# A change to a kernel

A Trainium2 kernel in raw Bass. Each change is traced through the code before it is run; then its result is given, and at the end why.

## The inputs

From the reference program:

~~~python
D_MODEL = 1024
BATCH = 1
SEQ = 1024
DEPTH = 1
HEAD_DIM = 64
N_ATT_HEADS = 6
N_KV_GROUPS = 2
ATT_WIDTH = N_ATT_HEADS * HEAD_DIM
KV_WIDTH = N_KV_GROUPS * HEAD_DIM
N_IDX_HEADS = 8
IDX_DIM = 32
TOPK_MAX = 256
Q_BLOCK = 128
CONV_CHANNELS = 384
SHORT_CONV_K = 3
N_CROSS_HEADS = 4
CROSS_WIDTH = N_CROSS_HEADS * HEAD_DIM
MEM_LEN = 256
N_BRANCHES = 3
D_FF = 2816
FFN_CONV_K = 3
ROPE_THETA = 500000.0
ROPE_FRACTION = 4
NORM_EPS = 1e-6
PROJ_SIZES = (ATT_WIDTH, KV_WIDTH, KV_WIDTH, N_IDX_HEADS * IDX_DIM, IDX_DIM, N_IDX_HEADS,
              3 * CONV_CHANNELS, CROSS_WIDTH, N_BRANCHES * D_MODEL)
PROJ_WIDTH = sum(PROJ_SIZES)
N_MIXERS = 2
N_MEM = 256
MEM_HEADS = 4
MEM_HD = 64
SB_HEADS = 12
SB_HD = 64
SB_BLOCK = 128
HG_HEADS = 6
HG_DK = 128
HG_DV = 128
HG_CHUNK = 64
D_FF_2 = 4 * D_MODEL
D_MIX = SB_HEADS * SB_HD + MEM_HEADS * MEM_HD
SB_PROJ = 3 * SB_HEADS * SB_HD + MEM_HEADS * MEM_HD
N_LAYERS_A = (DEPTH + N_MIXERS - 1) // N_MIXERS
LN_EPS = 1e-5
def setup_inputs(seed=0):
    out = dict(first_inputs(seed))
    for name, value in second_inputs(seed + 1).items():
        if name != "x":
            out[name + "_2"] = value
    return out
def setup_inputs(seed=0):
    import zlib
    import numpy as np
    out = dict(_drawn_inputs(seed))
    spreads = {}
    factors = {'b_gate': 8.0, 'g_mem': 8.0, 'g_ffn': 4.074, 'g_final': 2.702, 'ln_ffn_b_2': 2.782}
    for name, (base, spread) in spreads.items():
        noise = np.random.default_rng([zlib.crc32(name.encode()), seed]).standard_normal(out[name].shape)
        drawn = base * np.exp(spread * noise) if base else spread * noise
        out[name] = __import__('jax').numpy.asarray(drawn.astype(out[name].dtype))
    for name, factor in factors.items():
        out[name] = (out[name] * factor).astype(out[name].dtype)
    return out
~~~

## The kernel

This version passes the check below. Parts that the changes do not touch are left out, as marked.

~~~python
from contextlib import ExitStack
import numpy as np
import concourse.bass as bass
from concourse import mybir
F32 = mybir.dt.float32
F32R = mybir.dt.float32r
ACT = mybir.ActivationFunctionType
ALU = mybir.AluOpType
AX = mybir.AxisListType
P = 128
S = 1024
D = 1024
KB = D // P
TB = S // P
MEM = 256
# ... lines 16 to 24 left out
EPS_RMS, EPS_LN = 1e-6, 1e-5
ALPHA = 2.0 ** 0.25
SCALE = HD ** -0.5
# ... lines 28 to 78 left out
    first, last = DSA_X0[s - 2] - 1, DSA_X0[s - 1] - 2
    return first + (last - first) * j // (REP - 1)
LOGITS_AT = {}
for _n in range(REP * DSA_LEAD, REP * DSA_STEPS):
    LOGITS_AT.setdefault(logits_at(_n // REP, _n % REP), []).append(_n)
# ... lines 84 to 90 stand in the diff
    return [(r + a * half, r + (1 - a) * half, half) for r in range(0, rows, step) for a in range(2)]
# ... lines 92 to 132 left out
def cols(h):
    return slice(0, S) if h is None else slice(512 * h, 512 * h + 512)
# ... lines 135 to 137 left out
def squares_before(norm, k=0, h=None):
    return sum(len(pieces(n)) for n in range(1, norm)) + (place(norm, k, h) if k else 0)
def added_before(norm, k=0, h=None):
    return (sum(1 <= p[0] < KB - 2 for n in range(1, norm) for p in pieces(n))
            + (sum(1 <= p[0] < KB - 2 for p in pieces(norm)[:place(norm, k, h)]) if k else 0))
def summed_before(norm, k=0, h=None):
    return added_before(norm, k, h) - added_before(3)
def halves_before(norm, k=0):
# ... lines 146 to 160 left out
def build(nc, io, out):
    with ExitStack() as ctx:
        base = (nc.sbuf_base + 31) // 32 * 32
        def at(name, shape, dtype, kib):
            return nc.alloc_sbuf_tensor_at(name, shape, dtype, offset=base + int(kib * 1024))
        def sem(name):
            return ctx.enter_context(nc.semaphore(name))
        def pair(name):
            return [sem(f"{name}{s}") for s in range(2)]
        raw = at("raw", [P, RAW, D], F32, 0)
        w_hi = at("w_hi", [P, 2, D], F32R, 8)
        w_lo = at("w_lo", [P, 2, D], F32R, 16)
        a_hi = at("a_hi", [P, KB, S], F32R, 24)
# ... lines 174 to 180 stand in the diff
        zero = at("zero", [P, 8], F32, 111.75)
# ... lines 182 to 191 left out
        x_squares = at("x_squares", [P, KB, 512], F32, Y0 + 74)
        mem_squares = at("mem_squares", [P, KB, MEM], F32, Y0 + 90)
        m_hi = at("m_hi", [P, KB, MEM], F32R, Y0 + 74)
        m_lo = at("m_lo", [P, KB, MEM], F32R, Y0 + 82)
# ... lines 196 to 198 left out
        km_f = at("km_f", [P, 2, MEM], F32, Y0 + 94)
        vm_f = at("vm_f", [P, 2, MEM], F32, Y0 + 96)
        vm_t = at("vm_t", [P, 2, MEM], F32, Y0 + 90)
        m_in = at("m_in", [P, KB, MEM], F32, Y0 + 98)
# ... lines 203 to 216 left out
        x_res = at("x_res", [P, KB, S], F32, Y0)
# ... lines 218 to 241 left out
        t3_lo, t3_low_end = at("t3_lo", [P, 3, 512], F32R, Y0 + 32), at("t3_low_end", [P, 512], F32R, 105)
# ... lines 243 to 253 stand in the diff
        std, rstd = tiny[:, 32:40], tiny[:, 40:48]
        best = tiny[:, 48:96].rearrange("p (b e) -> p b e", e=8)
        taps_act, taps_dve = tiny[:, 96:96 + 6 * FG], tiny[:, 128:128 + 6 * FG]
        wi_f = tiny[:, 160:160 + TB * IDX_H].rearrange("p (i h) -> p i h", h=IDX_H)
        dense = ctx.enter_context(nc.psum_tensor("dense", [P, 2, S], F32))
        side = ctx.enter_context(nc.psum_tensor("side", [P, 2, S], F32))
# ... lines 260 to 264 left out
        x_loaded = [[sem(f"x_loaded{h}{c}") for c in range(4)] for h in range(2)]
# ... lines 266 to 279 stand in the diff
        y2_low = sem("y2_split_by_pool")
# ... lines 281 to 388 left out
        def _(sp):
            sp.dma_start(small[:, :], io["small"]).then_inc(consts_in, 16)
            for name in tuple(MATRICES)[:2]:
                sp.dma_start(mats[name][:, :], io[name]).then_inc(consts_in, 16)
# ... lines 393 to 398 left out
            for name in tuple(MATRICES)[2:]:
                sp.dma_start(mats[name][:, :], io[name]).then_inc(tables_in, 16)
# ... lines 401 to 410 left out
            for h in range(2):
                for k in range(KB):
                    sp.wait_ge(shifted, KB * (2 + h) + k + 1)
                    sp.dma_start(out[:, k, cols(h)], x_res[:, k, cols(h)]).then_inc(out_stored, 16)
# ... lines 415 to 417 left out
        def _(pool):
            def split(t, r, loads):
                pool.wait_ge(weights_loaded[r], loads)
                pool.tensor_tensor(w_hi[:, r % 2, :], raw[:, r, :], zero[:, 0:1].broadcast_to([P, D]), ALU.add).then_inc(weights_rounded, 1)
# ... lines 422 to 497 left out
            def pair_pieces(f):
# ... lines 499 to 507 left out
                pool.tensor_tensor(f_sum[:, :], w21, w22, ALU.add).then_inc(w_combined, 1)
# ... lines 509 to 546 left out
            def weight_pieces(i, c):
# ... lines 548 to 556 left out
                pool.tensor_tensor(w_sum, w21, w22, ALU.add).then_inc(w_combined, 1)
# ... lines 558 to 570 left out
            def weight_group(i):
# ... lines 572 to 584 left out
                for n in range(1, KB // 2):
# ... lines 586 to 589 left out
                    pool.tensor_tensor(w_hi[:, r, :], raw[:, r, :], zero[:, 0:1].broadcast_to([P, D]), ALU.add).then_inc(weights_rounded, 1)
# ... lines 591 to 598 left out
        def _(pe):
# ... lines 600 to 647 left out
            def first_two(t, u, ready, sums=None, spread=None, sums_at=2, spread_at=6, lag=4):
# ... lines 649 to 664 left out
                for m in range(2):
                    for b in range(KB):
                        if m == 0:
# ... lines 668 to 705 stand in the diff
                    pe.wait_ge(weights_split, t + m + 1)
# ... lines 707 to 712 left out
                half_product(t + 1, half_bank(norm, KB - 1, 1), a_hi, a_lo, 1, 0, KB, KB).then_inc(tile_done, 1)
# ... lines 714 to 724 stand in the diff
            for t in range(T_KI, T_MEM):
# ... lines 726 to 730 left out
                if t == 2:
# ... lines 732 to 736 left out
                    pe.wait_ge(mem_scaled, KB)
                    emptied(pe, T_KI)
                    for b in range(TB):
                        last = pe.matmul(side[:, 0, b * IDX_H:b * IDX_H + IDX_H], T[:, 0, b * P:b * P + P],
                                         small[:, SMALL["pick_wi"]:SMALL["pick_wi"] + IDX_H], start=True, stop=True,
                                         skip_group_check=True)
                    last.then_inc(wi_turned, 1)
            def memory_block(t, b):
# ... lines 745 to 748 left out
                last = product(t % 2, halves(dense, t % 2, MEM if own else S), m_hi if own else a_hi, m_lo if own else a_lo,
# ... lines 750 to 1064 left out
            def scores(n):
# ... lines 1066 to 1078 left out
                pe.matmul(z, qs_lo[:, s, q], ks[:, s, k], start=False, stop=True, skip_group_check=True).then_inc(z_ready, 1)
# ... lines 1080 to 1088 left out
            def values(u):
# ... lines 1090 to 1099 left out
                pe.matmul(o, sv[:, head % 3, kb, :], wt_lo[:, u % 2, c0:512], start=False, stop=group_end(u) is not None,
                          skip_group_check=True).then_inc(pv_done, 1)
# ... lines 1102 to 1226 left out
        def _(act):
            met_n = [0]
            def square(norm, k, h, u):
# ... lines 1230 to 1232 left out
                act.activation(T[:, k % 2 if k else 3, cols(h)], x_res[:, k, cols(h)], ACT.Square).then_inc(squares, 1)
            def round_first(t):
                act.wait_ge(tile_done, t - 1)
                act.wait_ge(weights_loaded[t % RAW], 16 * (t // RAW) + 16)
# ... lines 1237 to 1250 stand in the diff
            def normed_high(k, h):
                act.wait_ge(scaled, KB * (2 + h) + k + 1)
                act.activation(a_hi[:, k, cols(h)], normed(k, h), ACT.Copy).then_inc(parts["h2"][0], 1)
            def shift(norm, k, h, bias, which):
                act.wait_ge(scaled, KB * (2 * norm + h) + k + 1)
                act.activation(x_res[:, k, cols(h)], third(k)[:, cols(h)], ACT.Identity, bias=par(bias, k)).then_inc(shifted, 1)
                if which is not None:
                    act.drain()
                    act.activation(a_hi[:, k, cols(h)], x_res[:, k, cols(h)], ACT.Copy).then_inc(parts[which][0], 1)
            act.wait_ge(consts_in, CONSTS)
            def square_input(k, h):
                act.wait_ge(x_loaded[h][k // 2], 16)
                act.activation(x_squares[:, k, :] if h else T[:, k // 2, cols(k % 2)], x_in[:, k, cols(h)], ACT.Square
                               ).then_inc(x_squared, 1)
            for k in range(KB):
                square_input(k, 0)
# ... lines 1267 to 1279 stand in the diff
            for k in range(KB):
                act.activation(mem_squares[:, k, :], m_in[:, k, :], ACT.Square).then_inc(mem_squared, 1)
            def swap_rows(t):
                act.drain()
                for to, at_row, rows in swaps(t):
                    act.dma_start(T[to:to + rows, 3 - t % 2, :], T[at_row:at_row + rows, t % 2, :]).then_inc(swapped[t % 2], 16)
# ... lines 1286 to 1296 left out
            for t in range(T_KI, T_MEM):
# ... lines 1298 to 1300 left out
                act.activation(T[:, t % 2, :], dense[:, t % 2, :], ACT.Copy).then_inc(sums_free[t % 2], 1)
# ... lines 1302 to 1309 stand in the diff
                    swap_rows(t)
                if 2 <= t < T_K + 2:
                    stack_high(t - 2)
            def memory_copy(t, u, n, qc):
                act.wait_ge(tile_done, t + 1)
                dst, width = (km_f[:, n, :], MEM) if n < 2 else (vm_t[:, n - 2, :], MEM) if n < 4 else (qc[:, n - 4, :], S)
# ... lines 1316 to 1329 left out
            def second_exponentials(n):
# ... lines 1331 to 1333 left out
                for q in range(4):
                    e = 4 * (n % 2) + q
                    last = act.activation(T[:, n % 2, q * MEM:q * MEM + MEM], side[:, 0, q * MEM:q * MEM + MEM],
                                          ACT.Exp, bias=neg_max[:, e:e + 1], scale=SCALE,
                                          accum_out=row_sum[:, e:e + 1])
# ... lines 1339 to 1395 left out
            def round_queries(s):
# ... lines 1397 to 1399 left out
                act.activation(qq[group_rows(g), s % DSA_QUERIES, :, :], q_f[group_rows(g), :, i * P:i * P + P], ACT.Copy,
                               scale=-SCALE).then_inc(q_high, 1)
# ... lines 1402 to 1432 left out
            def exponentials(n):
                e = n % 8
                act.wait_ge(d_least, n + 1)
                act.activation(strip_of(n), strip_of(n), ACT.Exp, bias=row_least[:, e:e + 1], scale=-1.0,
                               accum_out=row_sum[:, e:e + 1]).then_inc(d_exp, 1)
# ... lines 1438 to 1466 left out
            for j in range(KB):
# ... lines 1468 to 1471 left out
                if j in (KB // 2 - 2, KB - 2):
                    half = slice(0, KB // 2) if j < KB // 2 else slice(KB // 2, KB)
                    act.dma_start(x_res[:, half, :], io["x_t"][:, half, :]).then_inc(x_back, 16)
            for k in range(KB - 2):
                square(1, k, None, T_WO)
# ... lines 1477 to 1483 stand in the diff
                if k == 3:
                    round_first(T_FF + 1)
                if k == 4:
# ... lines 1487 to 1493 stand in the diff
                for c in range(2):
# ... lines 1495 to 1498 left out
                    act.activation(T[:, slot, :], dense[:, t % 2, :], ACT.Copy, scale=tap(f, c, 0)).then_inc(tap_ready, 1)
# ... lines 1500 to 1534 left out
            def gate_tap(f, h):
# ... lines 1536 to 1538 left out
                act.activation(T[:, 2, cols(h)], T[:, 0, cols(h)], ACT.Copy, scale=tap(f, 0, 0)).then_inc(tap_ready, 1)
            def value_tap(f, h):
                act.wait_ge(product_ready, f)
                if h:
                    act.wait_ge(quad_taken, 3 * (f - FF_PLAIN) + 2)
                    act.activation(T[:, 3, cols(1)], T[:, 1, cols(1)], ACT.Copy, scale=tap(f, 1, 0)).then_inc(tap_ready, 1)
# ... lines 1545 to 1602 left out
            memory_copy(T_KV2, U_KV2, 0, None)
# ... lines 1604 to 1611 stand in the diff
            memory_copy(T_KV2 + 2, U_KV2 + 2, 2, None)
            for h in range(2):
                for k in range(KB):
                    high(2, k, h, x_res[:, k, :], "x2")
# ... lines 1616 to 1620 left out
            act.dma_start(spill_x, x_res[:, :, :]).then_inc(x_spilled, 16)
            def take_q(p, half, heads=range(2)):
# ... lines 1623 to 1627 left out
                for e in heads:
                    if 2 * p + e >= 3:
                        act.wait_ge(z_ready, HEAD_STEPS * (2 * p + e - 2))
                    for d in range(2):
                        last = act.activation(qs_hi[HD * d:HD * d + HD, (2 * p + e) % 3, x], src[HD * e:HD * e + HD, :], ACT.Copy,
                                              scale=SCALE)
# ... lines 1634 to 1666 left out
            for n in range(STICK_STEPS + PV_LAG + 1):
# ... lines 1668 to 1672 left out
                if n == STICK_STEPS:
                    act.dma_start(x_res[:, 0:2, :], spill_x[:, 0:2, :]).then_inc(x_returned[0], 16)
                    act.dma_start(x_res[:, 2:KB, :], spill_x[:, 2:KB, :]).then_inc(x_returned[1], 16)
# ... lines 1676 to 1710 left out
                square(3, k, None, U_OUT2)
# ... lines 1712 to 1718 stand in the diff
                if k == 3:
                    round_first(T_FF2 + 1)
                if k == 4:
# ... lines 1722 to 1728 stand in the diff
                for f in range(FG):
# ... lines 1730 to 1805 left out
            for k in range(KB // 2, KB):
# ... lines 1807 to 1813 stand in the diff
                if k == 2:
# ... lines 1815 to 1822 stand in the diff
            act.wait_ge(out_stored, 2 * KB * 16)
            meet(act, "act", met_n)
        @block.vector
        def _(dve):
            met_n = [0]
            def add_square(norm, k, h):
# ... lines 1829 to 1832 left out
                dve.tensor_tensor(T[:, 3, c], T[:, 3, c], T[:, k % 2, c], ALU.add).then_inc(added, 1)
            def add_residual(norm, k, h, u):
# ... lines 1835 to 1838 left out
                if k > 1:
# ... lines 1840 to 1866 stand in the diff
                dve.reciprocal(rstd[:, b], std[:, b]).then_inc(rstd_ready, 1)
            def scale_part(norm, k, h, src, dst, gain, used=None):
                c = cols(h)
                if k == 0:
                    dve.wait_ge(spread_ready, 2 * norm + h + 1)
                if used is not None and k >= 3:
                    dve.wait_ge(used, k - 2 + KB * h)
                dve.scalar_tensor_tensor(dst[:, c], src[:, c], par(gain, k), side[:, 0 if norm >= 3 else 1, c], ALU.mult, ALU.mult
                                         ).then_inc(scaled, 1)
            def low_part(k, h, src, which):
                c = cols(h)
# ... lines 1878 to 1884 stand in the diff
                if k >= 3:
                    dve.wait_ge(shifted, KB * (2 * (norm - 3) + h) + k - 2)
                scale_part(norm, k, h, x_res[:, k, :], third(k), gain)
# ... lines 1888 to 1890 left out
            def scale_input(k, h):
# ... lines 1892 to 1905 stand in the diff
                scale_input(k, 1)
                if k:
                    low_part(k - 1, 1, x_in[:, k - 1, :], "h")
# ... lines 1909 to 1925 stand in the diff
                                         ).then_inc(mem_scaled, 1)
# ... lines 1927 to 1930 left out
            def rotate(t, dst, rows=P):
                tab, r, c, other = 0 if t < T_K else 2, slice(0, rows), t % 2, 3 - t % 2
                dve.wait_ge(swapped[c], 16 * sum(len(swaps(u)) for u in range(c, t + 1, 2)))
                dve.tensor_tensor(T[r, other, :], T[r, other, :], rope_tab[r, tab + 1, :], ALU.mult)
                dve.tensor_tensor(dst, T[r, c, :], rope_tab[r, tab, :], ALU.mult)
                dve.drain()
                return dve.tensor_tensor(dst, dst, T[r, other, :], ALU.add)
# ... lines 1938 to 1950 left out
            dve.tensor_copy(tiny[:, 160:160 + TB * IDX_H], side[:, 0, 0:TB * IDX_H])
# ... lines 1952 to 1960 left out
            for n in range(IDX_STEPS):
# ... lines 1962 to 1965 left out
                if h == 0:
                    dve.tensor_scalar(sc, T[:, n % 2, 0:w], wi_f[:, i, h:h + 1], None, ALU.mult).then_inc(rel_used, 1)
# ... lines 1968 to 1974 left out
                dve.tensor_tensor(score[:, e - P:e], score[:, e - P:e], mats["causal_q"][:, :],
                                  ALU.add if i >= TOPK // P else ALU.subtract)
# ... lines 1977 to 2005 left out
            def memory_max(n):
# ... lines 2007 to 2010 left out
                dve.tensor_scalar(neg_max[:, e:e + 4], row_max[:, e:e + 4], -SCALE, None, ALU.mult).then_inc(lg_max, 1)
# ... lines 2012 to 2086 left out
            def gate_blocks(i):
                for j in range(2):
# ... lines 2089 to 2095 left out
                    dve.tensor_tensor(g1, dense[:, (t + 3) % 2, :], g1, ALU.mult).then_inc(sums_free[(t + 3) % 2], 1)
                    dve.wait_ge(tile_done, i * 8 + (t + 4))
                    dve.tensor_tensor(g2, side[:, j, :], g2, ALU.mult).then_inc(branch_free[j], 1)
                    dve.drain()
                    dve.tensor_tensor(g1, g1, g2, ALU.add).then_inc(part_ready, 1)
# ... lines 2101 to 2103 left out
            def mask(n):
# ... lines 2105 to 2113 left out
                dve.tensor_tensor_reduce(out=strip_of(n), in0=side[:, n % 2, 0:P * (i + 1)], in1=sc, scale=1.0, scalar=-TAKEN,
                                         op0=ALU.add, op1=ALU.min, accum_out=row_least[:, e:e + 1]).then_inc(d_least, 1)
            def normalise(n):
# ... lines 2117 to 2120 left out
                dve.tensor_scalar(strip_of(n), strip_of(n), inv_sum[:, e:e + 1], None, ALU.mult).then_inc(d_probs, 1)
# ... lines 2122 to 2151 left out
            def evict_half(norm, k, h, u, add):
                c = cols(h)
                if h is None:
                    add(k, c, dense[:, u % 2, :]).then_inc(sums_free[u % 2], 1)
# ... lines 2156 to 2158 left out
                add(k, c, half_bank(norm, k, h)).then_inc(half_evicted if h == 0 else sums_free[u % 2], 1)
            def add_out(k, h):
# ... lines 2161 to 2164 left out
                evict_half(1, k, h, T_WO + k, lambda k, c, src: dve.tensor_tensor(x_res[:, k, c], x_res[:, k, c], src, ALU.add))
# ... lines 2166 to 2172 left out
            def scale_normed(k, h):
                if k == 0:
                    dve.wait_ge(spread_ready, 2 + h + 1)
                dve.scalar_tensor_tensor(normed(k, h), x_res[:, k, cols(h)], par("g_ffn", k), side[:, 1, cols(h)], ALU.mult, ALU.mult
                                         ).then_inc(scaled, 1)
            def normed_low(k, h):
# ... lines 2179 to 2185 stand in the diff
                scale_normed(k, 0)
                if k:
# ... lines 2188 to 2194 stand in the diff
                scale_normed(k, 1)
# ... lines 2196 to 2198 left out
            def down(i, t0, u0, per, n0, behind=None, scale=1.0, tiles=KB):
                for n in range(tiles):
# ... lines 2201 to 2205 left out
                    if scale == 1.0:
                        dve.tensor_tensor(x_res[:, n, :], x_res[:, n, :], dense[:, u % 2, :], ALU.add
                                          ).then_inc(sums_free[u % 2], 1)
                    else:
                        dve.scalar_tensor_tensor(x_res[:, n, :], x_res[:, n, :], scale, dense[:, u % 2, :], ALU.mult, ALU.add
# ... lines 2211 to 2213 left out
            def plain_taps(f, branches=range(2)):
                for c in branches:
                    u, slot = up_at(f) + c, 2 * (f % 2) + c
                    dve.wait_ge(tap_ready, 2 * f + c + 1)
                    for d in (1, 2):
                        last = dve.scalar_tensor_tensor(T[:, slot, d:S], dense[:, u % 2, 0:S - d], tap(f, c, d), T[:, slot, d:S],
                                                        ALU.mult, ALU.add)
# ... lines 2221 to 2224 left out
            def inner_product(f, g, v):
                dve.wait_ge(acted, f + 1)
                dve.tensor_tensor(g, g, v, ALU.mult).then_inc(product_ready, 1)
# ... lines 2228 to 2230 left out
            def take_down(g, n):
# ... lines 2232 to 2236 left out
                dve.tensor_tensor(x_res[:, n, :], x_res[:, n, :], dense[:, u % 2, :], ALU.add).then_inc(sums_free[u % 2], 1)
            def pair_heads(f):
# ... lines 2239 to 2242 left out
                dve.tensor_tensor(T[:, 0, 0:512], quad_bank(1), part_copies[:, 0, :], ALU.add).then_inc(quad_taken, 1)
# ... lines 2244 to 2250 left out
                dve.tensor_tensor(T[:, 1, 512:S], own, part_copies[:, 2, :], ALU.add).then_inc(quad_taken, 1)
                dve.wait_ge(piece_done, 6 * k + 6)
                dve.tensor_tensor(T[:, 0, 512:S], quad_bank(2), part_copies[:, 1, :], ALU.add).then_inc(quad_taken, 1)
# ... lines 2254 to 2325 left out
            for n in range(KB):
                take_down(DOWNS - 1, n)
# ... lines 2328 to 2335 stand in the diff
                    scale_part(2, k, h, x_res[:, k, :], x_res[:, k, :], "g_final")
                    if k:
                        low_part(k - 1, h, x_res[:, k - 1, :], "x2")
                low_part(KB - 1, h, x_res[:, KB - 1, :], "x2")
            def take_q(p, half, heads=range(2)):
                src, x = project_bank(p, 0, half), slice(512 * half, 512 * half + 512)
                dve.wait_ge(q_rounded, 2 * p + half + 1)
                for e in heads:
                    r, s = slice(HD * e, HD * e + HD), (2 * p + e) % 3
                    for d in range(2):
                        last = dve.scalar_tensor_tensor(qs_lo[HD * d:HD * d + HD, s, x], src[r, :], SCALE,
                                                        qs_hi[r, s, x].bitcast(F32), ALU.mult, ALU.subtract)
# ... lines 2348 to 2382 left out
            for n in range(STICK_STEPS + PV_LAG + 1):
                e = n - PV_LAG - 1
                if e >= 0 and group_end(e) is not None:
                    head, th = group_end(e) // 2, group_end(e) % 2
                    dve.wait_ge(low_ready, group_end(e) + 1)
                    dve.tensor_tensor(y2_f[HD * (head % 2):HD * (head % 2) + HD, head // 2, 512 * th:512 * th + 512],
                                      out_bank(th)[0:HD, :], out_low[:, th, :], ALU.add).then_inc(y_copied, 1)
                if n < STICK_STEPS:
# ... lines 2391 to 2395 left out
                    dve.tensor_tensor_scan(strip[:, 0:width][:, ::-1], strip[:, 0:width][:, ::-1],
                                           zero[:, 0:1].broadcast_to([P, width]), before[:, 0:1] if kind == 2 else 1.0,
                                           ALU.mult, ALU.add).then_inc(scanned, 1)
# ... lines 2399 to 2420 left out
            def add_mixed(k, h):
# ... lines 2422 to 2425 left out
                evict_half(3, k, h, U_OUT2 + k, lambda k, c, src: dve.scalar_tensor_tensor(
                    x_res[:, k, c], x_res[:, k, c], ALPHA, src, ALU.mult, ALU.add))
# ... lines 2428 to 2432 left out
                    add_square(3, k - 1, None)
# ... lines 2434 to 2440 stand in the diff
                centre(3, k, 0)
            add_mixed(KB - 2, 1)
            for k in range(KB):
# ... lines 2444 to 2446 left out
                if k:
# ... lines 2448 to 2454 stand in the diff
            centre(3, 1, 1)
            for k in range(KB):
# ... lines 2457 to 2459 left out
                if k:
                    low_part(k - 1, 1, x_res[:, k - 1, :], "x3")
            low_part(KB - 1, 1, x_res[:, KB - 1, :], "x3")
            quads = [x_res[:, 4 * n:4 * n + 4, cols(h)] for n in range(2) for h in range(2)]
# ... lines 2464 to 2491 left out
            def sevenths(i, behind=None):
                for c in range(2):
                    pair = c - 2 + SEVENTHS
                    dve.wait_ge(parts["hidden2"][1], i * 8 + (4 * c - 4))
                    for n, (f, half) in enumerate(QUADS):
# ... lines 2497 to 2505 left out
                        dve.scalar_tensor_tensor(place, place, 0.0, place, ALU.max, ALU.mult).then_inc(squared, 1)
# ... lines 2507 to 2511 left out
            def squared_relu(i):
                for f in range(FG):
# ... lines 2514 to 2519 left out
                    dve.tensor_tensor(T[:, f, :], dense[:, u % 2, :], T[:, f, :], ALU.mult).then_inc(squared, 1)
# ... lines 2521 to 2534 left out
            def add_down(k, h):
# ... lines 2536 to 2538 left out
                evict_half(4, k, h, U_LAST + k, lambda k, c, src: dve.tensor_tensor(x_res[:, k, c], x_res[:, k, c], src, ALU.add))
# ... lines 2540 to 2542 left out
            for k in range(KB // 2, KB):
                add_down(k, 0)
# ... lines 2545 to 2551 stand in the diff
            add_down(KB // 2 + 1, 1)
# ... lines 2553 to 2557 left out
            for k in range(KB):
                scale_centred(4, k, 0, "ln2_g")
                if k == 1:
                    add_down(KB - 1, 1)
# ... lines 2562 to 2568 stand in the diff
                centre(4, k, 1)
# ... lines 2570 to 2574 left out
def blocks_of(w, rows, cols):
    return np.stack([w[r][:, cols] for r in rows], axis=1)
def pack(x):
    tiles = np.zeros((TILES, P, KB, P), np.float32)
    n = [0]
    def put(*parts):
        at = 0
        for w, rows, cols in parts:
            b = blocks_of(w, rows, cols)
            tiles[n[0], :, at:at + b.shape[1], :b.shape[2]] = b
            at += b.shape[1]
# ... lines 2586 to 2588 left out
    full = rows(*range(KB))
    w = x["w_in"][0]
    off = np.cumsum([0, 384, 128, 128, 256, 32, 8, CONV, CONV, CONV, 256])
    o_q, o_k, o_v, o_qi, o_ki, _, o_bg, o_cg, o_u, o_qc, o_gate = off
    def cols(o, j=0):
        return slice(o + P * j, o + P * j + P)
# ... lines 2595 to 2620 left out
    for f in range(FB):
        assert n[0] == up_at(f)
        put((x["w_up"][0], full, cols(0, f)))
        put((x["w_up"][0], full, cols(FF, f)))
# ... lines 2625 to 2627 left out
    for j in range(4):
        put((x["w_mem_kv_2"][0], full, cols(0, j)))
    w = x["w_in_sb_2"][0]
    o_k, o_v, o_qc = SB_H * HD, 2 * SB_H * HD, 3 * SB_H * HD
    for j in range(2):
        put((w, full, cols(o_qc, j)))
    for j in range(SB_H // 2):
        for o in (0, o_k, o_v):
            put((w, full, cols(o, j)))
    for j in range(KB):
        put((x["w_out_2"][0], full, cols(0, j)))
    for f0 in range(0, FB2, FG):
        group = range(f0, f0 + FG)
        for f in group:
            put((x["w_up_2"][0], full, cols(0, f)))
        for j in range(0, KB, 2):
            put((x["w_down_2"][0], rows(*group), cols(0, j)), (x["w_down_2"][0], rows(*group), cols(0, j + 1)))
    assert n[0] == TILES
# ... lines 2646 to 2652 stand in the diff
    for n, half in ((0, 4), (2, 8)):
        freq = np.float32(500000.0) ** (-np.arange(half, dtype=np.float32) / np.float32(half))
        ang = np.arange(S, dtype=np.float32)[:, None] * freq.astype(np.float32)[None, :]
        d = r % (8 * half)
        on = d < 2 * half
        tab[:, n] = np.where(on[:, None], np.cos(ang).T[d % half], 1.0)
        tab[:, n + 1] = np.where(on[:, None], np.where(d < half, -1.0, 1.0)[:, None] * np.sin(ang).T[d % half], 0.0)
    c = {k: np.ascontiguousarray(v, np.float32) for k, v in c.items()}
    c["rope_tab"] = tab
    return c
def small_params(x):
    s = np.zeros((P, SMALL_N), np.float32)
    def put(name, a):
        s[:, SMALL[name]:SMALL[name] + a.shape[1]] = a
    def by_block(v):
        return v.reshape(-1, P).T
    for name, src in (("g_mix", "g_mix"), ("g_mem", "g_mem"), ("g_ffn", "g_ffn"), ("ln1_g", "ln_mix_g_2"),
                      ("ln1_b", "ln_mix_b_2"), ("ln2_g", "ln_ffn_g_2"), ("ln2_b", "ln_ffn_b_2")):
# ... lines 2671 to 2693 left out
~~~

## The check

Each version is built for the chip and then run in the instruction-level simulator with its race detector on. The run must end, and the outputs must be finite and agree with the reference within bounds. A version can fail by a data race, a semaphore race, a deadlock, NaN or inf, wrong values, a read of memory that it has not written, or a refusal by the build. The simulator fills memory that was never written with NaN and refuses most reads of bytes that still belong to an earlier tile. The race detector takes semaphore waits and drains, with what follows from them, as order. Queue order serves between TensorE's matmuls and transposes, except in the row-tile case below; on another engine it does not order a compute instruction's write after an earlier compute instruction's read, whatever the distance. It also counts as data races, when nothing orders them, two engines on one PSUM bank and 32-partition quadrant, reads included; two matmuls from different row tiles of one tiling mode into one bank and quadrant; and two Pool instructions in which different Q7 cores both read or both write the same 16 partitions, the cores being counted from each operand's start partition. A wait on an engine's compute instruction covers its earlier compute instructions. Most reads of SBUF or PSUM bytes last written under another tensor's name are refused, padding included.

## Change 1, to the kernel above

~~~diff
--- before.py
+++ after.py
@@ -84,7 +84,7 @@
 QUERIES_AT = {logits_at(s - 1, 0): s for s in range(DSA_QUERIES, DSA_STEPS)}
 IDX_S = S - TOPK
 STACK = 3 * IDX_D
-MATRICES = {"ident": 104, "ones": 104.5, "causal_q": 107, "strict_q": 107.5}
+MATRICES = {"ident": 104, "mean": 104.5, "causal_q": 107, "strict_q": 107.5}
 BEFORE_INDEX = 4
 def swaps(t):
     step, half, rows = (HD, HD // 8, P) if t >= T_K else (IDX_D, IDX_D // 8, IDX_D if t == T_KI else P)
@@ -174,7 +174,7 @@
         a_lo = at("a_lo", [P, KB, S], F32R, 56)
         T = at("T", [P, 4, S], F32, 88)
         mats = {name: at(name, [P, P], F32, kib) for name, kib in MATRICES.items()}
-        ident, ones = mats["ident"], mats["ones"]
+        ident, mean = mats["ident"], mats["mean"]
         small = at("small", [P, SMALL_N], F32, 109.5)
         tiny = at("tiny", [P, 256], F32, 110.75)
         bias_now = tiny[:, 224:225]
@@ -243,11 +243,15 @@
         t1, t2 = (at(f"t{n}", [P, 4, 512], F32, Y0 + kib) for n, kib in ((1, 78), (2, 94)))
         t3, t3_end, t4 = at("t3", [P, 3, 512], F32, Y0 + 32), at("t3_end", [P, 512], F32, 105), at("t4", [P, 4, S], F32, 56)
         QUADS = ((0, 0), (1, 1), (0, 1), (1, 0))
+        def own_squares(h):
+            return side[:, 0, 512 * h:512 * h + 4]
+        def own_means(h):
+            return side[:, 0, 512 * h + 4:512 * h + 8]
         def low_half(q):
             return slice(0, 512) if q % 2 == 0 else slice(512, 1024)
         def par(name, k=0):
             return small[:, SMALL[name] + k:SMALL[name] + k + 1]
-        own_sum, own_total, own_square = tiny[:, 232:240], tiny[:, 240:248], tiny[:, 248:256]
+        own_var, own_mean, own_square = tiny[:, 232:240], tiny[:, 240:248], tiny[:, 248:256]
         row_max, neg_max = tiny[:, 0:8], tiny[:, 8:16]
         row_least = neg_max
         row_sum, inv_sum = tiny[:, 16:24], tiny[:, 24:32]
@@ -266,14 +270,14 @@
         mem_loaded, mem2_loaded = sem("mem_loaded"), sem("mem2_loaded")
         met = {e: sem(f"met_{e}") for e in ("pe", "act", "dve")}
         squares, added, summed = sem("squares_ready"), sem("squares_added"), sem("residuals_summed")
-        x_squared, mem_squared, mem_sum, mem_own = sem("x_squared"), sem("mem_squared"), sem("mem_sum"), sem("mem_own_sums")
-        mem_std, mem_diag, mem_spread, mem_scaled = sem("mem_std"), sem("mem_diagonals"), sem("mem_spread"), sem("mem_scaled")
+        x_squared, x_paired, mem_squared, mem_sum = sem("x_squared"), sem("x_squares_paired"), sem("mem_squared"), sem("mem_sum")
+        mem_std, mem_rstd, mem_spread, mem_scaled = sem("mem_std"), sem("mem_inverse_std"), sem("mem_spread"), sem("mem_scaled")
         half_tile, half_evicted = sem("half_tile_done"), sem("half_tile_evicted")
         sum_ready, own_ready = sem("sum_ready"), sem("own_sums_ready")
         std_ready, rstd_ready = sem("std_ready"), sem("inverse_std_ready")
-        diag_ready, spread_ready = sem("diagonals_ready"), sem("spread_ready")
+        spread_ready = sem("spread_ready")
         scaled, shifted = sem("scaled_ready"), sem("shifted_ready")
-        centred, mean_ready = sem("centred_ready"), sem("mean_ready")
+        centred, mean_spread = sem("centred_ready"), sem("mean_spread")
         parts = {n: (sem(n + "_rounded"), sem(n + "_split")) for n in (
             "h", "mem", "ym", "yc", "ya", "merged", "h2", "hidden", "x2", "mem2", "y2", "x3", "hidden2")}
         yc_ready = sem("conv_out_ready")
@@ -668,38 +672,50 @@
                             pe.wait_ge(ready, KB + b + 1)
                         last = half_product(t + m, dense[:, (u + m) % 2, cols(1)], a_hi, a_lo, 1, b, b + 1, KB)
                     last.then_inc(tile_done, 1)
-            def sum_part(src, c, at, start, stop):
-                return pe.matmul(side[:, at, c], ones[:, :], src[:, c], start=start, stop=stop)
+            def mean_part(src, h, start, stop):
+                return pe.matmul(side[:, 1, cols(h)], mean[:, :], src[:, cols(h)], start=start, stop=stop)
+            def own_part(to, src, start, stop):
+                for n in range(to.shape[-1]):
+                    last = pe.matmul(to[:, n:n + 1], src[:, P * n:P * n + P], mean[:, 0:1], start=start and n == 0, stop=stop,
+                                     skip_group_check=True)
+                return last
+            def spread_columns(to, values):
+                for n in range(values.shape[-1]):
+                    last = pe.matmul(to[:, P * n:P * n + P], values[:, n:n + 1].broadcast_to([P, P]), ident[:, :], start=True,
+                                     stop=True, skip_group_check=True)
+                return last
             def spread(norm, h):
-                pe.wait_ge(diag_ready, 2 * norm + h + 1)
-                pe.matmul(side[:, 0 if norm >= 3 else 1, cols(h)], ones[:, :], T[:, 2, cols(h)], start=True, stop=True
-                          ).then_inc(spread_ready, 1)
+                pe.wait_ge(rstd_ready, 2 * norm + h + 1)
+                spread_columns(side[:, 0 if norm >= 3 else 1, cols(h)], rstd[:, 4 * h:4 * h + 4]).then_inc(spread_ready, 1)
             def first_sums(h):
-                for k in range(KB):
-                    pe.wait_ge(x_squared, KB * h + k + 1)
-                    src = x_squares[:, k, :] if h else T[:, k // 2, cols(k % 2)]
-                    last = pe.matmul(side[:, 0, cols(h)], ones[:, :], src, start=k == 0, stop=k == KB - 1)
+                terms = KB if h else KB // 2
+                for k in range(terms):
+                    pe.wait_ge(x_squared, KB * h + k + 1) if h else pe.wait_ge(x_paired, k + 1)
+                    last = own_part(own_squares(h), x_squares[:, k, :] if h else T[:, k, cols(0)], k == 0, k == terms - 1)
                 last.then_inc(sum_ready, 1)
             def square_sums(norm, h):
                 pe.wait_ge(added, added_before(norm, KB - 3, h) + 1)
-                sum_part(T[:, 3, :], cols(h), 0, True, False)
+                own_part(own_squares(h), T[:, 3, cols(h)], True, False)
                 for k in (KB - 2, KB - 1):
                     pe.wait_ge(squares, squares_before(norm, k, h) + 1)
-                    last = sum_part(T[:, k % 2, :], cols(h), 0, False, k == KB - 1)
+                    last = own_part(own_squares(h), T[:, k % 2, cols(h)], False, k == KB - 1)
                 last.then_inc(sum_ready, 1)
             def moments(norm, h, u):
                 pe.wait_ge(summed, summed_before(norm, KB - 3, h) + 1)
-                sum_part(T[:, 2, :], cols(h), 1, True, False)
+                mean_part(T[:, 2, :], h, True, False)
+                own_part(own_means(h), T[:, 2, cols(h)], True, False)
                 pe.wait_ge(added, added_before(norm, KB - 3, h) + 1)
-                sum_part(T[:, 3, :], cols(h), 0, True, False)
+                own_part(own_squares(h), T[:, 3, cols(h)], False, False)
                 out_evicted(pe, norm, u, KB - 2, h)
-                sum_part(x_res[:, KB - 2, :], cols(h), 1, False, False)
+                mean_part(x_res[:, KB - 2, :], h, False, False)
+                own_part(own_means(h), x_res[:, KB - 2, cols(h)], False, False)
                 pe.wait_ge(squares, squares_before(norm, KB - 2, h) + 1)
-                sum_part(T[:, (KB - 2) % 2, :], cols(h), 0, False, False)
+                own_part(own_squares(h), T[:, (KB - 2) % 2, cols(h)], False, False)
                 out_evicted(pe, norm, u, KB - 1, h)
-                sum_part(x_res[:, KB - 1, :], cols(h), 1, False, True).then_inc(mean_ready, 1)
+                own_part(own_means(h), x_res[:, KB - 1, cols(h)], False, True)
                 pe.wait_ge(squares, squares_before(norm, KB - 1, h) + 1)
-                sum_part(T[:, (KB - 1) % 2, :], cols(h), 0, False, True).then_inc(sum_ready, 1)
+                own_part(own_squares(h), T[:, (KB - 1) % 2, cols(h)], False, True).then_inc(sum_ready, 1)
+                mean_part(x_res[:, KB - 1, :], h, False, True).then_inc(mean_spread, 1)
             def last_two(norm, t, u, sums):
                 for m in range(2):
                     pe.wait_ge(sums_free[(u + m) % 2], (u + m) // 2)
@@ -714,11 +730,11 @@
             def memory_squares():
                 for k in range(KB):
                     pe.wait_ge(mem_squared, k + 1)
-                    last = pe.matmul(side[:, 0, 0:MEM], ones[:, :], mem_squares[:, k, :], start=k == 0, stop=k == KB - 1)
+                    last = own_part(side[:, 0, 0:2], mem_squares[:, k, :], k == 0, k == KB - 1)
                 last.then_inc(mem_sum, 1)
             def memory_spread():
-                pe.wait_ge(mem_diag, 1)
-                pe.matmul(side[:, 1, 0:MEM], ones[:, :], T[:, 2, 0:MEM], start=True, stop=True).then_inc(mem_spread, 1)
+                pe.wait_ge(mem_rstd, 1)
+                spread_columns(side[:, 1, 0:MEM], rstd[:, 0:2]).then_inc(mem_spread, 1)
             pe.wait_ge(consts_in, CONSTS)
             first_sums(0)
             spread(0, 0)
@@ -1237,14 +1253,11 @@
                 act.activation(w_hi[:, t % 2, :], raw[:, t % RAW, :], ACT.Copy).then_inc(weights_rounded, 1)
             def root(norm, h):
                 b, eps = slice(4 * h, 4 * h + 4), EPS_LN if norm >= 3 else EPS_RMS
-                act.wait_ge(own_ready, 2 * norm + h + 1)
-                act.activation(std[:, b], own_sum[:, b], ACT.Sqrt, bias=eps, scale=1.0 / D).then_inc(std_ready, 1)
-            def diagonal(norm, h):
-                act.wait_ge(rstd_ready, 2 * norm + h + 1)
-                for n in range(4):
-                    q, e = slice(512 * h + P * n, 512 * h + P * n + P), 4 * h + n
-                    last = act.activation(T[:, 2, q], ident[:, :], ACT.Copy, scale=rstd[:, e:e + 1])
-                last.then_inc(diag_ready, 1)
+                if norm >= 3:
+                    act.wait_ge(own_ready, 2 * (norm - 3) + h + 1)
+                else:
+                    act.wait_ge(sum_ready, 2 * norm + h + 1)
+                act.activation(std[:, b], own_var[:, b] if norm >= 3 else own_squares(h), ACT.Sqrt, bias=eps).then_inc(std_ready, 1)
             def high(norm, k, h, src, which):
                 act.wait_ge(scaled, KB * (2 * norm + h) + k + 1)
                 act.activation(a_hi[:, k, cols(h)], src[:, cols(h)], ACT.Copy).then_inc(parts[which][0], 1)
@@ -1267,13 +1280,11 @@
             for k in range(2):
                 square_input(k, 1)
             root(0, 0)
-            diagonal(0, 0)
             for k in range(KB):
                 if k < KB - 2:
                     square_input(k + 2, 1)
                 high(0, k, 0, x_in[:, k, :], "h")
             root(0, 1)
-            diagonal(0, 1)
             for k in range(KB):
                 high(0, k, 1, x_in[:, k, :], "h")
             act.wait_ge(mem_loaded, 16)
@@ -1302,8 +1313,8 @@
                 if t < T_V and t != 1:
                     swap_rows(t)
                 if t == 1:
-                    act.wait_ge(mem_own, 1)
-                    act.activation(std[:, 0:2], own_sum[:, 0:2], ACT.Sqrt, bias=EPS_RMS, scale=1.0 / D).then_inc(mem_std, 1)
+                    act.wait_ge(mem_sum, 1)
+                    act.activation(std[:, 0:2], side[:, 0, 0:2], ACT.Sqrt, bias=EPS_RMS).then_inc(mem_std, 1)
                     for k in range(KB):
                         act.wait_ge(mem_scaled, k + 1)
                         act.activation(m_hi[:, k, :], m_in[:, k, :], ACT.Copy).then_inc(parts["mem"][0], 1)
@@ -1477,7 +1488,6 @@
             square(1, KB - 2, 0, T_WO)
             square(1, KB - 1, 0, T_WO)
             root(1, 0)
-            diagonal(1, 0)
             round_first(T_FF)
             square(1, KB - 2, 1, T_WO)
             for k in range(KB):
@@ -1487,7 +1497,6 @@
                     square(1, KB - 1, 1, T_WO)
                 normed_high(k, 0)
             root(1, 1)
-            diagonal(1, 1)
             for k in range(KB):
                 normed_high(k, 1)
             def plain_gated(f):
@@ -1604,8 +1613,6 @@
             round_weights(2)
             root(2, 0)
             root(2, 1)
-            for h in range(2):
-                diagonal(2, h)
             act.preload_act_table_set("exp_and_others")
             memory_copy(T_KV2 + 1, U_KV2 + 1, 1, None)
             round_weights(3)
@@ -1712,7 +1719,6 @@
             square(3, KB - 2, 0, U_OUT2)
             square(3, KB - 1, 0, U_OUT2)
             root(3, 0)
-            diagonal(3, 0)
             round_first(T_FF2)
             square(3, KB - 2, 1, U_OUT2)
             for k in range(KB):
@@ -1722,7 +1728,6 @@
                     square(3, KB - 1, 1, U_OUT2)
                 shift(3, k, 0, "ln1_b", "x3")
             root(3, 1)
-            diagonal(3, 1)
             for k in range(KB):
                 shift(3, k, 1, "ln1_b", "x3")
             def squared_relu(i):
@@ -1807,7 +1812,6 @@
                 square(4, k, 0, U_LAST)
             square(4, KB // 2, 1, U_LAST)
             root(4, 0)
-            diagonal(4, 0)
             square(4, KB // 2 + 1, 1, U_LAST)
             square(4, KB // 2 + 2, 1, U_LAST)
             for k in range(KB):
@@ -1815,8 +1819,6 @@
                     square(4, KB - 1, 1, U_LAST)
                 if k == 4:
                     root(4, 1)
-                if k == 5:
-                    diagonal(4, 1)
                 shift(4, k, 0, "ln2_b", None)
             for k in range(KB):
                 shift(4, k, 1, "ln2_b", None)
@@ -1840,27 +1842,16 @@
                     dve.wait_ge(summed, summed_before(norm, k, h))
                 dve.tensor_tensor(T[:, 2, c], x_res[:, 0, c] if k == 1 else T[:, 2, c], x_res[:, k, c], ALU.add
                                   ).then_inc(summed, 1)
-            def own_sums(norm, h):
+            def own_variance(norm, h):
                 b = slice(4 * h, 4 * h + 4)
-                def diagonals(at, total):
-                    for n in range(4):
-                        q, e = slice(512 * h + P * n, 512 * h + P * n + P), 4 * h + n
-                        last = dve.tensor_tensor_reduce(out=T[:, 2, q], in0=side[:, at, q], in1=ident[:, :], scale=1.0,
-                                                        scalar=0.0, op0=ALU.mult, op1=ALU.add, accum_out=total[:, e:e + 1])
-                    return last
-                if norm >= 3:
-                    dve.wait_ge(mean_ready, 2 * (norm - 3) + h + 1)
-                    diagonals(1, own_total)
-                    dve.drain()
-                    dve.scalar_tensor_tensor(own_square[:, b], own_total[:, b], 1.0 / D, own_total[:, b], ALU.mult, ALU.mult)
                 dve.wait_ge(sum_ready, 2 * norm + h + 1)
-                last = diagonals(0, own_sum)
-                if norm >= 3:
-                    dve.drain()
-                    dve.tensor_tensor(own_sum[:, b], own_sum[:, b], own_square[:, b], ALU.subtract)
-                    dve.drain()
-                    last = dve.tensor_scalar(own_sum[:, b], own_sum[:, b], 0.0, None, ALU.max)
-                last.then_inc(own_ready, 1)
+                dve.tensor_copy(own_mean[:, b], own_means(h))
+                dve.drain()
+                dve.tensor_tensor(own_square[:, b], own_means(h), own_mean[:, b], ALU.mult)
+                dve.drain()
+                dve.tensor_tensor(own_var[:, b], own_squares(h), own_square[:, b], ALU.subtract)
+                dve.drain()
+                dve.tensor_scalar(own_var[:, b], own_var[:, b], 0.0, None, ALU.max).then_inc(own_ready, 1)
             def inverse_roots(norm, h):
                 b = slice(4 * h, 4 * h + 4)
                 dve.wait_ge(std_ready, 2 * norm + h + 1)
@@ -1878,7 +1869,9 @@
                 low((a_hi[:, k, c], a_lo[:, k, c]), k, src[:, c], which, KB * h + k + 1)
             def centre(norm, k, h):
                 c = cols(h)
-                dve.scalar_tensor_tensor(x_res[:, k, c], side[:, 1, c], -1.0 / D, x_res[:, k, c], ALU.mult, ALU.add
+                if k == 0:
+                    dve.wait_ge(mean_spread, 2 * (norm - 3) + h + 1)
+                dve.scalar_tensor_tensor(x_res[:, k, c], side[:, 1, c], -1.0, x_res[:, k, c], ALU.mult, ALU.add
                                          ).then_inc(centred, 1)
             def scale_centred(norm, k, h, gain):
                 dve.wait_ge(centred, KB * (2 * (norm - 3) + h) + k + 1)
@@ -1892,14 +1885,14 @@
                 dve.wait_ge(x_loaded[h][k // 2], 16)
                 scale_part(0, k, h, x_in[:, k, :], x_in[:, k, :], "g_mix")
             dve.wait_ge(consts_in, CONSTS)
-            own_sums(0, 0)
+            for k in range(KB // 2):
+                dve.wait_ge(x_squared, 2 * k + 2)
+                dve.tensor_tensor(T[:, k, cols(0)], T[:, k, cols(0)], T[:, k, cols(1)], ALU.add).then_inc(x_paired, 1)
             inverse_roots(0, 0)
             for k in range(KB):
                 scale_input(k, 0)
                 if k:
                     low_part(k - 1, 0, x_in[:, k - 1, :], "h")
-                if k == 5:
-                    own_sums(0, 1)
             low_part(KB - 1, 0, x_in[:, KB - 1, :], "h")
             inverse_roots(0, 1)
             for k in range(KB):
@@ -1909,17 +1902,8 @@
             low_part(KB - 1, 1, x_in[:, KB - 1, :], "h")
             dve.wait_ge(mem_loaded, 16)
             dve.wait_ge(mem_sum, 1)
-            for n in range(2):
-                q = slice(P * n, P * n + P)
-                last = dve.tensor_tensor_reduce(out=T[:, 2, q], in0=side[:, 0, q], in1=ident[:, :], scale=1.0, scalar=0.0,
-                                                op0=ALU.mult, op1=ALU.add, accum_out=own_sum[:, n:n + 1])
-            last.then_inc(mem_own, 1)
             dve.wait_ge(mem_std, 1)
-            dve.reciprocal(rstd[:, 0:2], std[:, 0:2])
-            dve.drain()
-            for n in range(2):
-                last = dve.tensor_scalar(T[:, 2, P * n:P * n + P], ident[:, :], rstd[:, n:n + 1], None, ALU.mult)
-            last.then_inc(mem_diag, 1)
+            dve.reciprocal(rstd[:, 0:2], std[:, 0:2]).then_inc(mem_rstd, 1)
             dve.wait_ge(mem_spread, 1)
             for k in range(KB):
                 dve.scalar_tensor_tensor(m_in[:, k, :], m_in[:, k, :], par("g_mem", k), side[:, 1, 0:MEM], ALU.mult, ALU.mult
@@ -2179,7 +2163,6 @@
                 dve.wait_ge(parts["h2"][0], KB * h + k + 1)
                 dve.tensor_tensor(a_lo[:, k, cols(h)], normed(k, h), a_hi[:, k, cols(h)].bitcast(F32), ALU.subtract
                                   ).then_inc(parts["h2"][1], 1)
-            own_sums(1, 0)
             inverse_roots(1, 0)
             add_out(KB - 2, 1)
             for k in range(KB):
@@ -2188,7 +2171,6 @@
                     normed_low(k - 1, 0)
                 if k == 3:
                     add_out(KB - 1, 1)
-            own_sums(1, 1)
             normed_low(KB - 1, 0)
             inverse_roots(1, 1)
             for k in range(KB):
@@ -2328,8 +2310,6 @@
                 if 1 < n < KB - 1:
                     add_square(2, n - 1, None)
             for h in range(2):
-                own_sums(2, h)
-            for h in range(2):
                 inverse_roots(2, h)
             for h in range(2):
                 for k in range(KB):
@@ -2434,7 +2414,7 @@
             add_mixed(KB - 2, 0)
             add_square(3, KB - 3, None)
             add_mixed(KB - 1, 0)
-            own_sums(3, 0)
+            own_variance(3, 0)
             centre(3, 0, 0)
             inverse_roots(3, 0)
             for k in range(1, 6):
@@ -2448,7 +2428,7 @@
                     low_part(k - 1, 0, x_res[:, k - 1, :], "x3")
                 if k == 3:
                     add_mixed(KB - 1, 1)
-            own_sums(3, 1)
+            own_variance(3, 1)
             low_part(KB - 1, 0, x_res[:, KB - 1, :], "x3")
             inverse_roots(3, 1)
             centre(3, 0, 1)
@@ -2545,7 +2525,7 @@
                 if k < KB - 1:
                     add_square(4, k - 1, 0 if k > KB // 2 else None)
             add_down(KB // 2, 1)
-            own_sums(4, 0)
+            own_variance(4, 0)
             centre(4, 0, 0)
             inverse_roots(4, 0)
             centre(4, 1, 0)
@@ -2562,7 +2542,7 @@
                 if k < 3:
                     centre(4, k + 5, 0)
                 if k == 3:
-                    own_sums(4, 1)
+                    own_variance(4, 1)
                 if k == 4:
                     inverse_roots(4, 1)
             for k in range(6):
@@ -2646,7 +2626,7 @@
     return tiles.reshape(TILES, P, D)
 def constants():
     r = np.arange(P)
-    c = {"ident": np.eye(P), "ones": np.ones((P, P))}
+    c = {"ident": np.eye(P), "mean": np.full((P, P), 1.0 / D)}
     c["causal_q"] = np.where(r[None, :] <= r[:, None], 0.0, NEG)
     c["strict_q"] = np.where(r[None, :] < r[:, None], 0.0, NEG)
     tab = np.zeros((P, 4, S), np.float32)
~~~

### Trace

1. Hunks in order.
- `ones` becomes `mean`, filled with 1/D, same slot.
- New `own_squares(h)`, `own_means(h)`: columns 512h..512h+3 and 512h+4..512h+7 of `side[:, 0]`.
- Semaphores: `x_paired`, `mem_rstd`, `mean_spread` added; `diag_ready`, `mem_own`, `mem_diag`, `mean_ready` gone.
- PE: `mean_part`, `own_part`, `spread_columns`; `spread` waits on `rstd_ready`; `first_sums(0)` on `x_paired`; `moments` reordered; memory sums and spread rewritten.
- ACT: `root` reads PSUM for norms 0 to 2; `diagonal` removed; memory root waits on `mem_sum`.
- DVE: `own_variance` for norms 3, 4; `centre` waits on `mean_spread`; pairing loop on `T`; all `own_sums` removed.

2. Banks. `side` is [128, 2, 1024] fp32: `side[:,0,0:512]` = A0, `side[:,0,512:]` = A1, `side[:,1,...]` = B0, B1.

3. Legality and values. `own_part`: lhsT `src[:, 128n:128n+128]`, rhs `mean[:, 0:1]`, output [128,1]: token 128n+m lands on partition m, as the old diagonal gave. 1/D is inside `mean`, so dropping `scale=1.0 / D` and using `-1.0` in `centre` agree. `spread_columns`: out[m,j] = sum over k of rstd[k,n]·ident[k,j] = rstd[j,n], correct. Its stationary operand has step 0; the Trainium skill does not say whether that is refused. `own_variance` takes one PSUM input per instruction, with drains between.

4. Written-bits. The Trainium skill, "PSUM — Partial Sum Buffer", states that a start clears the bits of the whole bank on the written quadrants, and that a matmul without start overwrites where the bit is clear. `own_part` starts only at n == 0 of the first term; columns 1..3 overwrite, later terms add. In `moments`, `own_means` starts first (column 4), and `own_squares` follows with `False`: columns 0..3 are clear and overwrite. `spread_columns` never accumulates. Sums are right.

5. Norm 0, half 0. ACT writes `T[:, k//2, cols(k%2)]`, `x_squared` = k+1. DVE pair k waits 2k+2 (2, 4, 6, 8), PE waits `x_paired` 1..4, `sum_ready` = 1, `root(0,0)` reads A0, `std_ready` 1, `rstd_ready` 1, `spread(0,0)` writes B0. Half 1: `x_squared` 9..16, A1, `sum_ready` 2. One chain each; no cycle.

6. Is `rstd` overwritten while PE reads it? `inverse_roots(n,h)` follows DVE's `scale_part` of the previous norm, which waited on `spread_ready`; that wait orders PE's read. For memory, `reciprocal(rstd[:, 0:2])` follows `scale_input(0,0)` and its `spread_ready` ≥ 1. `std[:, 0:2]` is rewritten by ACT after `high(0,k,·)` waited on `scaled`, which covers the earlier reciprocal.

7. Memory path. `memory_squares` writes A0 after `mem_squared`, from ACT instructions later than `root(0,0)`; a wait covers earlier ones. ACT reads `side[:,0,0:2]` after `mem_sum`. The `wi` matmul into A0 waits `mem_scaled` = 8, which follows `mem_std`. `memory_spread` writes B0; DVE's last reads of B0 precede the reciprocal that raises `mem_rstd`. Ordered.

8. Removed `diagonal` waits: `act.wait_ge(rstd_ready, ...)`. `root(n,1)` writes `std[:,4:8]`, a different range from half 0; the next norm's root follows ACT waits on `scaled`. `root(2,·)` follows `normed_high`, which waits `scaled` ≥ 17 and up to 32. Covered.

9. Removed `own_sums` waits for norms 1, 2: `dve.wait_ge(sum_ready)`. `inverse_roots` waits `std_ready`, which follows `root`'s wait on `sum_ready`, so DVE regains that order at `inverse_roots`. In norm 1 the only instruction between the old `own_sums(1,1)` and `inverse_roots(1,1)` is `normed_low(7,0)`, touching `a_lo`, `normed`, `a_hi`, none read by `square_sums`. Norms 0 and 2 likewise (`low_part`, or nothing).

10. `moments`, norm 3, h = 0. PE order at the end: `own_means` last term, `own_squares` last term with `sum_ready` = 7, then `mean_part(x_res[:,7])` into B0 with `mean_spread` = 1. DVE `own_variance(3,0)` waits `sum_ready` ≥ 7 and reads A0 only; the trailing matmul writes B0. Different banks. `centre(3,0,0)` waits `mean_spread` ≥ 2·0+0+1 = 1 before reading B0. Values: (3,1) 2, (4,0) 3, (4,1) 4, each `k == 0` call first: `centre(3, 0, 0)`, `centre(3, 0, 1)`, `centre(4, 0, 0)`, and `for k in range(6)` leading to `centre(4, k, 1)`. The lines after `centre(4, k, 1)` are left out. `centre` overwrites `x_res[:, 6..7]`, read by PE; `mean_spread` is the last instruction of `moments` and covers them. ACT's squares of `x_res` are covered through `squares` waits made by PE before it. `own_ready`: 1..4 against `2*(norm-3)+h+1`.

11. `spread(3,h)` writes A_h whole, over the columns DVE read: chain `own_ready`, `std_ready`, `rstd_ready`. Ordered. `moments(3,1)` uses A1, B1 while DVE reads A0, B0. `moments(4,h)` follows evictions by DVE later than its norm 3 reads.

12. Does PE now write A banks that ACT read in `root` (norms 1, 2) without order? `spread(n,h)` waits `rstd_ready` 2n+h+1, following `std_ready`, so any PE work after `spread(n,h)` is ordered after the read of A_h. PE work between `square_sums(n,h)` and `spread(n,h)` likely does not target A_h, since DVE read it before in that window. `half_bank` is left out; if it lies in A1 during half 0, bank A0 is unaffected, and `square_sums(n,1)` waits `squares` that follow the evictions.

13. `T[:,2]` was formerly rewritten by DVE, ACT and read by `spread`; now only `moments` reads it for norms 3, 4. Later writers of `T`: after norm 0, ACT copies to `T[:, t%2]` follow `root` (PE reads covered by `sum_ready`, DVE pair writes by `x_paired`). After norm 1, taps into `T[:, slot]` follow `root(1,1)`. For norm 4, `third(k)` written by `scale_centred` follows `spread_ready`. Where `third` and `normed` lie is left out. No read of `T[:,2]` depended on the removed writes in printed lines: `rotate` reads rows `swap_rows` writes, and `T[:, 0..3, :]` is fully written by `square_input(·,0)`.

14. `swaps(t)` writes only part of `T[:, 3 - t%2]`? Line: ranges cover 2·half rows per step; the other rows are multiplied by a zero table entry, so they need only be finite. They hold squares or pair sums, later the products that `rotate` left there, finite. Before the change `T[:,2]` held diagonals; equally finite now.

15. `own_square` read by the subtract, `own_var` by the max: each behind a drain. `own_mean[:, b]` rewritten in norm 4 long after, with drains between.

16. Weighing. Every new PSUM access has a semaphore chain in the printed lines, counts agree, and the accumulation flags give right sums. The riskiest new access is DVE reading B_h in `centre` while the reordered `mean_part` finishes, closed by `dve.wait_ge(mean_spread, 2 * (norm - 3) + h + 1)`. Remaining risk: the step-0 stationary operand, or an order lost in left-out lines. The version is expected to pass.

Verdict before the run: it passes the check (chance of passing: 77 in 100).

### Result

The version passed the check. It also gave the right result on a Trainium2 chip.

## Why change 1 passed

A near version failed with a data race:

~~~text
PsumBankConflict: PSUM bank conflict (core 0): DVE READ(side) and the earlier PE WRITE(side) both use PSUM bank 4, partitions 0-31, and nothing orders them: the earlier instruction is PE instruction #9441 and engine DVE is only synchronized with PE instructions through #9437.
Prior Instruction I-12392 :  PE Matmult out=[dt.float32@side_set+3:[[2048, 128], [1, 1]]] in=[dt.float32@mean_56_set:[[128, 128], [1, 1]], dt.float32@T_54_set+1408:[[4096, 128], [1, 128]]] start_tensor_calc=False stop_tensor_calc=True tile_size=(128, 128) tile_position=(0, 0)  update:S[sum_ready]++1
[cut]
~~~

From that version to this one:

~~~diff
--- before.py
+++ after.py
@@ -278,5 +278,5 @@
         spread_ready = sem("spread_ready")
         scaled, shifted = sem("scaled_ready"), sem("shifted_ready")
-        centred, mean_ready, mean_spread = sem("centred_ready"), sem("mean_ready"), sem("mean_spread")
+        centred, mean_spread = sem("centred_ready"), sem("mean_spread")
         parts = {n: (sem(n + "_rounded"), sem(n + "_split")) for n in (
             "h", "mem", "ym", "yc", "ya", "merged", "h2", "hidden", "x2", "mem2", "y2", "x3", "hidden2")}
@@ -713,5 +713,5 @@
                 own_part(own_squares(h), T[:, (KB - 2) % 2, cols(h)], False, False)
                 out_evicted(pe, norm, u, KB - 1, h)
-                own_part(own_means(h), x_res[:, KB - 1, cols(h)], False, True).then_inc(mean_ready, 1)
+                own_part(own_means(h), x_res[:, KB - 1, cols(h)], False, True)
                 pe.wait_ge(squares, squares_before(norm, KB - 1, h) + 1)
                 own_part(own_squares(h), T[:, (KB - 1) % 2, cols(h)], False, True).then_inc(sum_ready, 1)
@@ -1845,10 +1845,9 @@
             def own_variance(norm, h):
                 b = slice(4 * h, 4 * h + 4)
-                dve.wait_ge(mean_ready, 2 * (norm - 3) + h + 1)
+                dve.wait_ge(sum_ready, 2 * norm + h + 1)
                 dve.tensor_copy(own_mean[:, b], own_means(h))
                 dve.drain()
                 dve.tensor_tensor(own_square[:, b], own_means(h), own_mean[:, b], ALU.mult)
                 dve.drain()
-                dve.wait_ge(sum_ready, 2 * norm + h + 1)
                 dve.tensor_tensor(own_var[:, b], own_squares(h), own_square[:, b], ALU.subtract)
                 dve.drain()
~~~

`own_squares(h)` and `own_means(h)` are columns 512h..512h+3 and 512h+4..512h+7 of `side[:, 0]`, so they share one PSUM bank. The message and the Trainium skill, "PSUM — Partial Sum Buffer", give the same rule: two engines on one bank and quadrant must be ordered, even on disjoint columns.

In `moments`, the last `own_means` term is followed by four `own_squares` matmuls, and the fourth raises `sum_ready`. This version opens `own_variance` with `dve.wait_ge(sum_ready, 2 * norm + h + 1)`, so VectorE reads the bank only after the last of these writes. The trailing `mean_part` writes `side[:, 1]`, another bank, and `centre` waits for it on `mean_spread`.

The near version opened with a wait on `mean_ready`, raised before those four matmuls, and waited on `sum_ready` only before the subtract. The message fits this order. I-12392 writes `side_set+3` from `T` at offset 1408 = 1024 + 3·128, which is `T[:, 1]`, n = 3, half 0, and it raises `sum_ready`. DVE was synchronized through #9437 and the write is #9441, four later. The message does not name the read; it is likely `dve.tensor_copy(own_mean[:, b], own_means(h))`. The near version on a chip: not run.

The trace in hindsight. Step 10 decided it (`sum_ready` ≥ 7 before reading A0), though step 16 ranked `centre` as the riskiest access.

Three steps hold false words; none changes the outcome.
- Step 6, "`scale_part` of the previous norm": before norm 2 it is `scale_normed`.
- Step 9, "Norms 0 and 2 likewise (`low_part`, or nothing)": the old `own_sums(0, 1)` stood at `k == 5`, so `scale_input(6, 0)`, `scale_input(7, 0)` and three `low_part` calls lie between.
- Step 13, "only `moments` reads it": `add_residual` reads `T[:, 2, c]` too.

Steps 11 to 13 rested on left-out lines (`out_evicted`, `half_bank`, `third`, `normed`). The build and the chip run settle the step-0 stationary operand here; the race detector found no lost order.

To carry over. When a change packs two matmul results into different columns of one PSUM bank and quadrant, check that another engine's first read of either waits on the last matmul of the two results, not only on the one that completes the columns it reads, unless the later matmuls wait for that read.
